# A change to a kernel

A Trainium2 kernel in Tile for eight cores. Each change is traced through the code before it is run; then its result is given, and at the end why.

## The inputs

From the reference program:

~~~python
D_MODEL = 1024
BATCH = 1
SEQ = 2048
DEPTH = 1
EPS = 1e-6
CONV_WIDTH = 4
MIX_WIDTH = 2 * D_MODEL
ATT_HEAD_DIM = 64
ATT_WIDTH = MIX_WIDTH // 4
ATT_HEADS = ATT_WIDTH // ATT_HEAD_DIM
Q_BLOCK = 128
SSD_HEAD_DIM = 64
SSD_WIDTH = MIX_WIDTH // 2
SSD_HEADS = SSD_WIDTH // SSD_HEAD_DIM
SSD_GROUPS = 2
SSD_STATE = 128
SSD_CHUNK = 128
SSD_CONV_DIM = SSD_WIDTH + 2 * SSD_GROUPS * SSD_STATE
DT_MIN = 0.001
DT_MAX = 0.1
LRU_WIDTH = MIX_WIDTH // 4
LRU_BLOCKS = 8
LRU_BLOCK_DIM = LRU_WIDTH // LRU_BLOCKS
LRU_C = 8.0
IN_SIZES = (ATT_WIDTH, ATT_WIDTH, ATT_WIDTH, ATT_WIDTH, ATT_HEADS,
            SSD_WIDTH, SSD_CONV_DIM, SSD_HEADS,
            LRU_WIDTH, LRU_WIDTH)
D_IN = sum(IN_SIZES)
kernel_name = 'hymba_fox_ssd_rglru_hybrid'
~~~

The reference program's inputs, by name, type and shape, before any split over the cores:

~~~text
x: bfloat16 [1, 2048, 1024]
norm_g: bfloat16 [1, 1024]
w_in: bfloat16 [1, 1024, 5656]
q_norm_g: bfloat16 [1, 64]
k_norm_g: bfloat16 [1, 64]
forget_b: bfloat16 [1, 8]
ssd_conv_w: bfloat16 [1, 4, 1536]
ssd_conv_b: bfloat16 [1, 1536]
ssd_dt_bias: bfloat16 [1, 16]
ssd_a_log: bfloat16 [1, 16]
ssd_d: bfloat16 [1, 16]
ssd_norm_g: bfloat16 [1, 1024]
lru_conv_w: bfloat16 [1, 4, 512]
lru_conv_b: bfloat16 [1, 512]
lru_w_a: bfloat16 [1, 8, 64, 64]
lru_b_a: bfloat16 [1, 512]
lru_w_x: bfloat16 [1, 8, 64, 64]
lru_b_x: bfloat16 [1, 512]
lru_lambda: bfloat16 [1, 512]
w_out: bfloat16 [1, 2048, 1024]
~~~

## The kernel

This version passes the check below.

~~~python
import math
import concourse.bass as bass
from concourse import mybir
from concourse.libnrt import PhysicalAddress, get_dma_mask_from_physical, logical_to_physical_core_id
AF = mybir.ActivationFunctionType
ALU = mybir.AluOpType
AX = mybir.AxisListType
BF = mybir.dt.bfloat16
F32 = mybir.dt.float32
GROUPS = [list(range(8))]
NEG = -30000.0
C_Q, C_K, C_V, C_ZA, C_F = 0, 512, 1024, 1536, 2048
C_ZS, C_XS, C_BC, C_DT, C_XL, C_ZL = 2056, 3080, 4104, 4616, 4632, 5144
def input_shard_spec():
    s = ("core_a", "core_b", "hbm")
    return {
        "forget_b": (None, s),
        "ssd_dt_bias": (None, s),
        "ssd_a_log": (None, s),
        "ssd_d": (None, s),
        "lru_conv_w": (None, None, s),
        "lru_conv_b": (None, s),
        "lru_w_a": (None, s, None, None),
        "lru_b_a": (None, s),
        "lru_w_x": (None, s, None, None),
        "lru_b_x": (None, s),
        "lru_lambda": (None, s),
    }
def kernel(tc, ins, outs):
    nc = tc.nc
    out = outs[0][0]
    from contextlib import ExitStack
    with ExitStack() as es:
        sb = es.enter_context(tc.sbuf_pool(name="sb", bufs=1))
        wk = es.enter_context(tc.sbuf_pool(name="wk", bufs=2))
        psG = es.enter_context(tc.psum_pool(name="psG", bufs=4))
        psS = es.enter_context(tc.psum_pool(name="psS", bufs=3))
        psV = es.enter_context(tc.psum_pool(name="psV", bufs=1))
        def gps(dt=F32):
            return psG.tile([128, 512 if dt == F32 else 1024], dt, name="g")
        def bcast(ap, shape):
            return ap.to_broadcast(shape)
        nosync = mybir.DependencyInfo(mybir.DependencyClass.NoSync, mybir.DependencyReason.DATA)
        sync = mybir.DependencyInfo(mybir.DependencyClass.Sync, mybir.DependencyReason.DATA)
        phase = {"gate": None, "ops": []}
        def act(out, in_, func, **kw):
            i = nc.scalar.activation(out=out, in_=in_, func=func, **kw)
            if func in (AF.Exp, AF.Ln, AF.Silu, AF.Tanh):
                if phase["gate"] is not None:
                    tc.add_manual_dep(i.ins, phase["gate"].ins.name, nosync, reason="table phase")
                phase["ops"].append(i)
            return i
        def table_gate(func):
            g = nc.scalar.preload_act_table_set(func)
            for o in phase["ops"]:
                tc.add_manual_dep(g.ins, o.ins.name, nosync, reason="table phase")
            phase["gate"], phase["ops"] = g, []
        table_gate("natural_log_exp_and_others")
        pid = nc.sync.partition_id()
        x_sb = sb.tile([128, 2, 1024], BF, name="x_sb")
        for t in range(2):
            for ph in range(2):
                nc.sync.dma_start(
                    out=x_sb[ph * 64:(ph + 1) * 64, t, :],
                    in_=ins["x"][0][bass.ds(pid * 64 + (t * 2 + ph) * 512, 64), :],
                )
        g_bc = sb.tile([128, 1024], BF, name="g_bc", tag="g_bc")
        nc.scalar.dma_start(out=g_bc[:], in_=ins["norm_g"][0:1, :].to_broadcast([128, 1024]))
        w_in = ins["w_in"][0].rearrange("(k p) c -> p k c", p=128)
        vlast = [None]
        def load_w(name, segs, width, after=None):
            w = sb.tile([128, 8, width], BF, name=name, tag=name)
            o = 0
            for base, n in segs:
                d = nc.sync.dma_start(out=w[:, :, o:o + n], in_=w_in[:, :, bass.ds(pid * n + base, n)])
                if after is not None:
                    tc.add_manual_dep(d.ins, after.ins.name, sync, reason="load order")
                o += n
            return w
        dma = nc.sync.dma_start
        def col(ap):
            return ap[:, :].rearrange("o c -> c o")
        cwT = ins["ssd_conv_w"][0].rearrange("k c -> c k")
        cbT = ins["ssd_conv_b"][:, :].rearrange("o c -> c o")
        small = lambda n, w, dt=BF: sb.tile([128, w], dt, name=n)
        W0 = load_w("W0", [(C_Q, 64), (C_K, 64)], 128)
        qkg = small("qkg", 1)
        dma(out=qkg[0:64, :], in_=col(ins["q_norm_g"]))
        dma(out=qkg[64:128, :], in_=col(ins["k_norm_g"]))
        WV = load_w("WV", [(C_V, 64), (C_F, 1), (C_DT, 2)], 67)
        b3 = small("b3", 3)
        dma(out=b3[:, 0:1], in_=ins["forget_b"][:, :].to_broadcast([128, 1]))
        dma(out=b3[:, 1:3], in_=ins["ssd_dt_bias"][:, :].to_broadcast([128, 2]))
        al = small("al", 2)
        dma(out=al[:], in_=ins["ssd_a_log"][:, :].to_broadcast([128, 2]))
        lam = small("lam", 1)
        dma(out=lam[64:128, :], in_=col(ins["lru_lambda"]))
        W2 = load_w("W2", [(C_BC, 64), (C_XL, 64)], 128)
        cw2 = small("cw2", 5)
        dma(out=cw2[0:64, 0:4], in_=cwT[bass.ds(pid * 64 + 1024, 64), :])
        dma(out=cw2[0:64, 4:5], in_=cbT[bass.ds(pid * 64 + 1024, 64), :])
        dma(out=cw2[64:128, 0:4], in_=ins["lru_conv_w"][0].rearrange("k c -> c k"))
        dma(out=cw2[64:128, 4:5], in_=col(ins["lru_conv_b"]))
        Wg = small("Wg", 128)
        dma(out=Wg[64:128, 0:64], in_=ins["lru_w_x"][0, 0])
        dma(out=Wg[64:128, 64:128], in_=ins["lru_w_a"][0, 0])
        bg = small("bg", 1)
        dma(out=bg[0:64, :], in_=col(ins["lru_b_x"]))
        dma(out=bg[64:128, :], in_=col(ins["lru_b_a"]))
        W1 = load_w("W1", [(C_XS, 128)], 128)
        cw1 = small("cw1", 5)
        dma(out=cw1[:, 0:4], in_=cwT[bass.ds(pid * 128, 128), :])
        dma(out=cw1[:, 4:5], in_=cbT[bass.ds(pid * 128, 128), :])
        dsk = small("dsk", 1)
        for h in range(2):
            dma(out=dsk[h * 64:(h + 1) * 64, :], in_=ins["ssd_d"][:, h:h + 1].to_broadcast([64, 1]))
        ng = small("ng", 8)
        dma(out=ng[:], in_=ins["ssd_norm_g"][0].rearrange("(r p) -> p r", p=128))
        def tri(name, keep, fill, base_val, mult, step, op):
            t = sb.tile([128, 128], BF, name=name)
            nc.gpsimd.memset(t[:], keep)
            nc.gpsimd.affine_select(out=t[:], in_=t[:], compare_op=op, fill=fill, base=base_val,
                                    pattern=[[step, 128]], channel_multiplier=mult)
            return t
        ident = tri("ident", 1.0, 0.0, 0, 1, -1, ALU.is_equal)
        qa = sb.tile([128, 2048], BF, name="qa")
        ka = sb.tile([128, 2048], BF, name="ka")
        vo = sb.tile([128, 16, 128], BF, name="vo")
        raw2 = sb.tile([128, 4 + 2048], BF, name="raw2", tag="raw2")
        raw1 = sb.tile([128, 4 + 2048], BF, name="raw1", tag="raw1")
        cpad = sb.tile([128, 16, 70], BF, name="cpad")
        wpad = [sb.tile([128, 4, 70], BF, name=f"wpad{i}") for i in range(2)]
        ones = sb.tile([128, 128], BF, name="ones")
        on512 = sb.tile([128, 128], BF, name="on512")
        blk = sb.tile([128, 128], BF, name="blk")
        onesf = sb.tile([128, 16], F32, name="onesf")
        fp = sb.tile([128, 2, 16], F32, name="fp")
        vm = nc.vector.memset
        vm(blk[:], 0.0)
        vm(blk[0:64, 0:64], 1.0 / 64)
        vm(blk[64:128, 64:128], 1.0 / 64)
        ONE2 = 1.0019378662109375
        vm(ones[:].bitcast(F32), ONE2)
        vm(on512[:], 0.25 / 512)
        vm(qa[64:69, :].bitcast(F32), ONE2)
        vm(cpad[:].rearrange("p c j -> p (c j)").bitcast(F32), ONE2)
        for i in range(2):
            vm(wpad[i][:].rearrange("p c j -> p (c j)").bitcast(F32), ONE2)
        vm(vo[:].bitcast(F32)[:, :, 32:64], ONE2)
        vm(raw2[:, 0:4], 0.0)
        vm(raw1[:, 0:4], 0.0)
        vm(Wg[0:64, :], 0.0)
        vm(onesf[:], 1.0)
        vm(fp[:, 1, 0:1], 0.0)
        ss = sb.tile([128, 2], F32, name="ss")
        rs = sb.tile([128, 2], F32, name="rs")
        xps = []
        for t in range(2):
            junk = wk.tile([128, 1024], BF, name="junk", tag="w2a")
            nc.scalar.activation(out=junk[:], in_=x_sb[:, t, :], func=AF.Square, accum_out=ss[:, t:t + 1])
            act(rs[:, t:t + 1], ss[:, t:t + 1], AF.Ln, scale=1.0 / 1024, bias=1e-6)
            act(rs[:, t:t + 1], rs[:, t:t + 1], AF.Exp, scale=-0.5)
            u = wk.tile([128, 1024], BF, name="u", tag="w2b")
            pt = gps(BF)
            for hh in range(2):
                sl = slice(hh * 512, (hh + 1) * 512)
                st = nc.vector.scalar_tensor_tensor(out=u[:, sl], in0=x_sb[:, t, sl], scalar=rs[:, t:t + 1],
                                               in1=g_bc[:, sl], op0=ALU.mult, op1=ALU.mult)
                if t == 1 and hh == 0:
                    tc.add_manual_dep(st.ins, xcopy.ins.name, nosync, reason="first piece first")
                for k in range(hh * 4, hh * 4 + 4):
                    nc.tensor.transpose(out=pt[:, k * 128:(k + 1) * 128], in_=u[:, k * 128:(k + 1) * 128],
                                        identity=ident[:])
            for ph in range(2):
                xp = sb.tile([128, 8, 64], BF, name=f"xp{t}{ph}", tag=f"xp{t}{ph}")
                src = pt[:].rearrange("p (k a i) -> p k a i", k=8, a=2)[:, :, ph, :]
                if ph == 0:
                    xcopy = nc.vector.tensor_copy(out=xp[:], in_=src)
                else:
                    nc.scalar.copy(out=xp[:], in_=src)
                xps.append(xp)
        uu = [sb.tile([128, 8, 8, 64], BF, name=f"uT{p}", tag="U", bufs=4) for p in range(4)]
        with tc.collective(replica_groups=GROUPS, shared_outs=[t[:] for t in uu], sems=4) as cc:
            incs = [cc.remote_dma_broadcast_einops(uu[p][:], xps[p][:], remote_sem=cc.sems[p],
                                                   repeat="R p k i -> S p k R i") for p in range(4)]
            for p in range(4):
                cc.wait_inc(cc.sems[p], incs[p], acquire=[uu[p][:]])
        uT = [t[:].rearrange("p k r i -> p k (r i)") for t in uu]
        R = slice(64, 128)
        tri_le = tri("tri_le", 1.0, 0.0, 0, -1, 1, ALU.is_ge)
        tri_gt = tri("tri_gt", 1.0, 0.0, 0, 1, -1, ALU.is_gt)
        maskS = tri("maskS", 0.0, NEG, 0, 1, -1, ALU.is_ge)
        maskT = tri("maskT", 0.0, NEG, 0, -1, 1, ALU.is_ge)
        qkgs = sb.tile([128, 1], F32, name="qkgs")
        pts = nc.gpsimd.tensor_scalar
        def pmul(o, i, c):
            pts(out=o, in0=i, scalar1=c, scalar2=1.0, op0=ALU.mult, op1=ALU.mult)
        pmul(qkgs[0:64, :], qkg[0:64, :], 0.125)
        pmul(qkgs[64:128, :], qkg[64:128, :], 1.0)
        cf2 = sb.tile([128, 5], F32, name="cf2")
        cf1 = sb.tile([128, 5], F32, name="cf1")
        nc.gpsimd.tensor_copy(out=cf2[:], in_=cw2[:])
        nc.gpsimd.tensor_copy(out=cf1[:], in_=cw1[:])
        cd2 = sb.tile([128, 4, 128], BF, name="cd2")
        sp4 = sb.tile([128, 2], F32, name="sp4")
        t_ab = sb.tile([128, 4], F32, name="t_ab")
        bgh = sb.tile([128, 1], F32, name="bgh")
        aexp = sb.tile([128, 2], F32, name="aexp")
        diagD = sb.tile([128, 128], BF, name="diagD")
        ngf = sb.tile([128, 8], F32, name="ngf")
        dskf = sb.tile([128, 1], F32, name="dskf")
        def late_params():
            act(t_ab[R, 0:1], lam[R, :], AF.Abs)
            act(t_ab[R, 1:2], t_ab[R, 0:1], AF.Exp, scale=-1.0)
            act(t_ab[R, 2:3], t_ab[R, 1:2], AF.Ln, bias=1.0)
            act(aexp[:], al[:], AF.Exp)
            pts(out=t_ab[R, 3:4], in0=lam[R, :], scalar1=-1.0, scalar2=0.0, op0=ALU.mult, op1=ALU.max)
            nc.gpsimd.tensor_tensor(out=t_ab[R, 3:4], in0=t_ab[R, 3:4], in1=t_ab[R, 2:3], op=ALU.add)
            pmul(sp4[R, 0:1], t_ab[R, 3:4], 4.0)
            pmul(sp4[R, 1:2], t_ab[R, 3:4], -4.0)
            pmul(aexp[:], aexp[:], -1.0)
        def later_params():
            for cd, cf in ((cd2, cf2),):
                for j in range(4):
                    pts(out=cd[:, j, :], in0=ident[:], scalar1=cf[:, j:j + 1], scalar2=1.0, op0=ALU.mult, op1=ALU.mult)
            pmul(bgh[:], bg[:], 0.5)
            pmul(dskf[:], dsk[:], 1.0)
            pmul(ngf[:], ng[:], 0.5)
            pts(out=diagD[:], in0=ident[:], scalar1=dskf[:], scalar2=1.0, op0=ALU.mult, op1=ALU.mult)
        post = [sb.tile([128, 1024], BF, name=f"post{h}") for h in range(2)]
        xsS = sb.tile([128, 2048], BF, name="xsS")
        szA = sb.tile([128, 2048], BF, name="szA")
        szS = sb.tile([128, 2048], BF, name="szS")
        z3 = sb.tile([128, 16, 3], F32, name="z3")
        def proj(W, b):
            ps = gps()
            for k in range(8):
                nc.tensor.matmul(ps[:], lhsT=W[:, k, :], rhs=uT[b][:, k, :], start=(k == 0), stop=(k == 7))
            return ps
        def rawproj(W, raw, b):
            ps = proj(W, b)
            nc.scalar.copy(out=raw[:, 4 + b * 512:4 + (b + 1) * 512], in_=ps[:])
        def xs_conv(b):
            ps = proj(W1, b)
            c0 = 4 + b * 512
            nc.scalar.copy(out=raw1[:, c0:c0 + 512], in_=ps[:])
            acc = wk.tile([128, 512], F32, name="acc", tag="w2a")
            nc.scalar.activation(out=acc[:], in_=ps[:], func=AF.Identity, scale=cf1[:, 3:4], bias=cf1[:, 4:5])
            for j in (1, 2, 3):
                nc.vector.scalar_tensor_tensor(out=(xsS[:, b * 512:(b + 1) * 512] if j == 3 else acc[:]),
                                               in0=raw1[:, c0 - j:c0 - j + 512], scalar=cf1[:, 3 - j:4 - j],
                                               in1=acc[:], op0=ALU.mult, op1=ALU.add)
        def conv(raw, cd, b):
            ps = gps()
            c0 = 4 + b * 512
            for j in range(4):
                nc.tensor.matmul(ps[:], lhsT=cd[:, 3 - j, :], rhs=raw[:, c0 - j:c0 - j + 512], start=(j == 0),
                                 stop=(j == 3))
            return ps
        qk_t = {}
        def qk_proj(b):
            ps = proj(W0, b)
            bs = slice(b * 512, (b + 1) * 512)
            sq = wk.tile([128, 512], BF, name="sq", tag="w1b")
            nc.scalar.activation(out=sq[:], in_=ps[:], func=AF.Square)
            qk_t[b] = ps, sq
        def qk_norm(b):
            ps, sq = qk_t[b]
            bs = slice(b * 512, (b + 1) * 512)
            p2 = gps()
            nc.tensor.matmul(p2[:], lhsT=blk[:], rhs=sq[:], start=True, stop=True)
            rq = wk.tile([128, 512], F32, name="rq", tag="w2b")
            act(rq[:], p2[:], AF.Ln, bias=1e-6)
            act(rq[:], rq[:], AF.Exp, scale=-0.5)
            nc.vector.scalar_tensor_tensor(out=qa[0:64, bs], in0=ps[0:64, :], scalar=qkgs[0:64, :], in1=rq[0:64, :],
                                           op0=ALU.mult, op1=ALU.mult)
            nc.vector.scalar_tensor_tensor(out=ka[0:64, bs], in0=ps[R, :], scalar=qkgs[R, :], in1=rq[R, :],
                                           op0=ALU.mult, op1=ALU.mult)
        def v_proj(b):
            ps = gps()
            pv = ps[:, 0:268].rearrange("p (t c) -> p t c", t=4)
            for t in range(4):
                for k in range(8):
                    nc.tensor.matmul(pv[:, t, :], lhsT=uT[b][:, k, t * 128:(t + 1) * 128], rhs=WV[:, k, :],
                                     start=(k == 0), stop=(k == 7))
            vlast[0] = nc.scalar.copy(out=vo[:, b * 4:(b + 1) * 4, 0:64], in_=pv[:, :, 0:64])
            nc.vector.tensor_tensor(out=z3[:, b * 4:(b + 1) * 4, :], in0=pv[:, :, 64:67],
                                    in1=b3[:].unsqueeze(1).to_broadcast([128, 4, 3]), op=ALU.add)
        for b in range(4):
            qk_proj(b)
            v_proj(b)
            qk_norm(b)
            if b == 1:
                late_params()
                rawproj(W2, raw2, 0)
                xs_conv(0)
                W4 = load_w("W4", [(C_ZA, 64), (C_ZL, 64)], 128, after=vlast[0])
                W3 = load_w("W3", [(C_ZS, 128)], 128)
        rawproj(W2, raw2, 1)
        xs_conv(1)
        nc.vector.tensor_scalar(out=z3[:, :, 0:1], in0=z3[:, :, 0:1], scalar1=-1.0, scalar2=None, op0=ALU.mult)
        e3 = sb.tile([128, 16, 3], F32, name="e3")
        act(e3[:], z3[:], AF.Abs)
        act(e3[:], e3[:], AF.Exp, scale=-1.0)
        act(e3[:], e3[:], AF.Ln, bias=1.0)
        sp3 = sb.tile([128, 16, 3], F32, name="sp3")
        nc.vector.scalar_tensor_tensor(out=sp3[:], in0=z3[:], scalar=0.0, in1=e3[:], op0=ALU.max, op1=ALU.add)
        adt = sb.tile([128, 16, 2], BF, name="adt")
        nc.vector.tensor_tensor(out=adt[:], in0=sp3[:, :, 1:3], in1=aexp[:].unsqueeze(1).to_broadcast([128, 16, 2]),
                                op=ALU.mult)
        adf = adt[:].rearrange("p c h -> p (c h)")
        adx = sb.tile([128, 16, 2, 64], BF, name="adx")
        nc.gpsimd.tensor_copy(out=adx[:], in_=adt[:].unsqueeze(3).to_broadcast([128, 16, 2, 64]))
        segs = []
        for b in range(4):
            seg = sb.tile([128, 4, 2, 128], BF, name="seg", tag="seg", bufs=2)
            nc.gpsimd.tensor_tensor(out=seg[:].rearrange("p c h s -> p (c h) s"),
                                    in0=tri_gt[:].unsqueeze(1).to_broadcast([128, 8, 128]),
                                    in1=adf[:, b * 8:(b + 1) * 8].unsqueeze(2).to_broadcast([128, 8, 128]),
                                    op=ALU.mult)
            segs.append(seg)
        def split(dst_hi, dst_lo, src, tmp):
            nc.vector.tensor_copy(out=dst_hi, in_=src)
            nc.vector.tensor_tensor(out=tmp, in0=src, in1=dst_hi, op=ALU.subtract)
            nc.vector.tensor_copy(out=dst_lo, in_=tmp)
        nc.vector.tensor_copy(out=fp[:, 0, :], in_=sp3[:, :, 0])
        nc.vector.tensor_tensor_scan(out=fp[:, 1, 1:16], data0=onesf[:, 0:15], data1=fp[:, 0, 0:15], initial=0.0,
                                     op0=ALU.mult, op1=ALU.add)
        fh = sb.tile([128, 2, 16], BF, name="fh")
        fl = sb.tile([128, 2, 16], BF, name="fl")
        ft = sb.tile([128, 2, 16], F32, name="ft")
        split(fh[:], fl[:], fp[:], ft[:])
        pc = gps()
        nc.tensor.matmul(pc[:, 0:16], lhsT=tri_le[:], rhs=fh[:, 0, :], start=True, stop=False)
        nc.tensor.matmul(pc[:, 0:16], lhsT=tri_le[:], rhs=fl[:, 0, :], start=False, stop=False)
        nc.tensor.matmul(pc[:, 0:16], lhsT=ones[:], rhs=fh[:, 1, :], start=False, stop=False)
        nc.tensor.matmul(pc[:, 0:16], lhsT=ones[:], rhs=fl[:, 1, :], start=False, stop=True)
        c1 = sb.tile([128, 16], F32, name="c1")
        c2 = sb.tile([128, 16], F32, name="c2")
        nc.vector.tensor_copy(out=c1[:], in_=pc[:, 0:16])
        nc.vector.tensor_copy(out=cpad[:, :, 66], in_=c1[:])
        nc.vector.tensor_tensor(out=c2[:], in0=c1[:], in1=cpad[:, :, 66], op=ALU.subtract)
        nc.vector.tensor_copy(out=cpad[:, :, 67], in_=c2[:])
        nc.vector.tensor_tensor(out=c1[:], in0=c2[:], in1=cpad[:, :, 67], op=ALU.subtract)
        nc.vector.tensor_copy(out=cpad[:, :, 68], in_=c1[:])
        for b in range(4):
            pr = gps()
            for t in range(4):
                nc.tensor.matmul(pr[0:69, t * 128:(t + 1) * 128], lhsT=cpad[:, b * 4 + t, 0:69], rhs=ident[:],
                                 start=True, stop=True)
            nc.scalar.copy(out=ka[64:69, b * 512:(b + 1) * 512], in_=pr[64:69, :])
        pd = gps()
        nc.tensor.matmul(pd[:, 0:32], lhsT=tri_gt[:], rhs=adf, start=True, stop=True)
        nc.tensor.matmul(pd[:, 32:64], lhsT=ones[:], rhs=adf, start=True, stop=True)
        dec = sb.tile([128, 2, 16, 2], F32, name="dec")
        act(dec[:].rearrange("p a c h -> p (a c h)"), pd[:, 0:64], AF.Exp)
        dtd = sb.tile([128, 16, 2], F32, name="dtd")
        nc.vector.tensor_tensor(out=dtd[:], in0=sp3[:, :, 1:3], in1=dec[:, 0], op=ALU.mult)
        mxs = {}
        def att_max(b, ts):
            if b not in mxs:
                mxs[b] = wk.tile([128, 4, 4], F32, name="mx"), wk.tile([128, 4], F32, name="nw")
                if b < 3:
                    nc.vector.memset(mxs[b][0][:], -3.0e38)
            mx, nw = mxs[b]
            for t in ts:
                q0 = (b * 4 + t) * 128
                for j in range(b + 1):
                    w = 512 if j < b else (t + 1) * 128
                    ps = psS.tile([128, 512], F32, name="s")
                    nc.tensor.matmul(ps[:, 0:w], lhsT=qa[0:69, q0:q0 + 128], rhs=ka[0:69, j * 512:j * 512 + w],
                                     start=True, stop=(j < b), skip_group_check=True)
                    if j == b:
                        nc.tensor.matmul(ps[:, w - 128:w], lhsT=ident[:], rhs=maskS[:], start=False, stop=True,
                                         skip_group_check=True)
                    nc.vector.tensor_reduce(out=mx[:, t, j:j + 1], in_=ps[:, 0:w], axis=AX.X, op=ALU.max)
            if ts[-1] != 3:
                return
            nc.vector.tensor_reduce(out=nw[:], in_=mx[:], axis=AX.X, op=ALU.max, negate=True)
            wp = wpad[b % 2]
            nc.vector.tensor_scalar(out=nw[:], in0=nw[:], scalar1=2.0, scalar2=None, op0=ALU.add)
            nc.vector.tensor_copy(out=wp[:, :, 64], in_=nw[:])
            nc.vector.tensor_tensor(out=wp[:, :, 65], in0=nw[:], in1=wp[:, :, 64], op=ALU.subtract)
            pw = gps()
            for t in range(4):
                nc.tensor.matmul(pw[0:69, t * 128:(t + 1) * 128], lhsT=wp[:, t, 0:69], rhs=ident[:], start=True, stop=True)
            nc.scalar.copy(out=qa[64:66, b * 512:(b + 1) * 512], in_=pw[64:66, :])
        E = sb.tile([128, 2048], BF, name="E")
        sE = sb.tile([128, 16, 2, 128], BF, name="sE", tag="sE")
        def decay(b):
            pe = gps()
            for c in range(4):
                nc.tensor.matmul(pe[:, c * 128:(c + 1) * 128],
                                 lhsT=adx[:, b * 4 + c].rearrange("p h e -> p (h e)"),
                                 rhs=tri_le[:], start=True, stop=True)
            act(E[:, b * 512:(b + 1) * 512], pe[:], AF.Exp)
            for i in range(2):
                pg = gps()
                for j in range(4):
                    nc.tensor.matmul(pg[:, j * 128:(j + 1) * 128], lhsT=segs[b][:, i * 2 + j // 2, j % 2, :], rhs=tri_le[:],
                                     start=True, stop=True)
                cc0 = b * 4 + i * 2
                act(sE[:, cc0:cc0 + 2].rearrange("p c h s -> p (c h s)"), pg[:], AF.Exp)
        rawproj(W2, raw2, 2)
        xs_conv(2)
        decay(0)
        att_max(0, (0, 1, 2, 3))
        rawproj(W2, raw2, 3)
        xs_conv(3)
        decay(1)
        att_max(1, (0, 1, 2, 3))
        decay(2)
        att_max(2, (0, 1, 2, 3))
        decay(3)
        later_params()
        table_gate("silu_and_others")
        tr = [sb.tile([128, 1024], F32, name=f"tr{h}") for h in range(2)]
        th = [sb.tile([128, 1024], F32, name=f"th{h}") for h in range(2)]
        ixc = [sb.tile([128, 1024], BF, name=f"ixc{h}") for h in range(2)]
        pgrp = nc.sync.snap(pid // 4)
        BC = sb.tile([128, 2, 2048], BF, name="BC", tag="BC")
        BT, CT = BC[:, 0, :], BC[:, 1, :]
        def bc_proj(b):
            h, a = divmod(b, 2)
            cs = slice(a * 512, (a + 1) * 512)
            bs = slice(b * 512, (b + 1) * 512)
            ps = conv(raw2, cd2, b)
            act(post[h][0:64, cs], ps[0:64, :], AF.Silu, bias=cf2[0:64, 4:5])
            nc.scalar.activation(out=post[h][R, cs], in_=ps[R, :], func=AF.Identity, bias=cf2[R, 4:5])
        bc_last = [None]
        def bc_exchange():
            e = sb.tile([128, 8, 1024], BF, name="ev", tag="ev")
            with tc.collective(replica_groups=GROUPS, shared_outs=[e[:]], sems=4) as cc:
                for b in range(4):
                    h, a = divmod(b, 2)
                    bc_proj(b)
                    cs = slice(a * 512, (a + 1) * 512)
                    dst = e[h * 64:(h + 1) * 64, :, cs]
                    inc = cc.remote_dma_broadcast_einops(dst, post[h][0:64, cs], remote_sem=cc.sems[b],
                                                         repeat="R p f -> S p R f")
                    cc.wait_inc(cc.sems[b], inc, acquire=[dst])
            for h in range(2):
                hs = slice(h * 1024, (h + 1) * 1024)
                eh = e[h * 64:(h + 1) * 64]
                for j in range(2):
                    js = slice(j * 64, (j + 1) * 64)
                    nc.sync.dma_start(out=BT[js, hs], in_=eh[:, bass.ds(pgrp * 2 + j, 1), :])
                    bc_last[0] = nc.sync.dma_start(out=CT[js, hs], in_=eh[:, bass.ds(pgrp * 2 + 4 + j, 1), :])
        def lru_gates(b):
            h, a = divmod(b, 2)
            cs = slice(a * 512, (a + 1) * 512)
            gp = psV.tile([128, 512], F32, name="pv")
            nc.tensor.matmul(gp[:], lhsT=Wg[:], rhs=post[h][:, cs], start=True, stop=True)
            ti = wk.tile([128, 512], BF, name="ti", tag="w1b")
            act(ti[R, :], gp[0:64, :], AF.Tanh, scale=0.5, bias=bgh[0:64, :])
            act(tr[h][R, cs], gp[R, :], AF.Tanh, scale=0.5, bias=bgh[R, :])
            act(th[h][R, cs], tr[h][R, cs], AF.Tanh, scale=sp4[R, 0:1], bias=sp4[R, 0:1])
            nc.vector.scalar_tensor_tensor(out=ixc[h][R, cs], in0=ti[R, :], scalar=1.0, in1=post[h][R, cs],
                                           op0=ALU.add, op1=ALU.mult)
        def xs_silu(b):
            bs = slice(b * 512, (b + 1) * 512)
            act(xsS[:, bs], xsS[:, bs], AF.Silu)
        def z_proj(W, dst, b):
            ps = proj(W, b)
            t = wk.tile([128, 512], BF, name="zt", tag="w1a")
            act(t[:], ps[:], AF.Tanh, scale=0.5)
            nc.vector.scalar_tensor_tensor(out=dst[:, b * 512:(b + 1) * 512], in0=t[:], scalar=1.0, in1=ps[:],
                                           op0=ALU.add, op1=ALU.mult)
        Sall = sb.tile([128, 17, 128], BF, name="Sall", tag="raw1")
        nc.gpsimd.memset(Sall[:, 0, :], 0.0)
        xpad = [sb.tile([128, 4, 2, 128], BF, name=f"xpad{i}") for i in range(2)]
        for i in range(2):
            nc.gpsimd.memset(xpad[i][:], 0.0)
        mixS = [sb.tile([128, 8, 2, 64], BF, name=f"mixS{h}", tag=f"xp0{h}") for h in range(2)]
        mixA = [sb.tile([128, 8, 2, 64], BF, name=f"mixA{h}", tag=f"xp1{h}") for h in range(2)]
        recvS = [sb.tile([128, 8, 128], BF, name=f"recvS{h}", tag=("W2", "W1")[h]) for h in range(2)]
        recvA = [sb.tile([128, 8, 128], BF, name=f"recvA{h}", tag=("W4", "W3")[h]) for h in range(2)]
        ssd_t = {}
        def ssd_a(b):
            c4 = slice(b * 4, (b + 1) * 4)
            pcb = psS.tile([128, 512], F32, name="s")
            for c in range(4):
                cc_ = slice((b * 4 + c) * 128, (b * 4 + c + 1) * 128)
                nc.tensor.matmul(pcb[:, c * 128:(c + 1) * 128], lhsT=BT[:, cc_], rhs=CT[:, cc_], start=True, stop=True)
            CB = wk.tile([128, 4, 128], BF, name="CB", tag="w1b")
            nc.vector.tensor_tensor(out=CB[:], in0=pcb[:].rearrange("p (c l) -> p c l", c=4),
                                    in1=tri_le[:].unsqueeze(1).to_broadcast([128, 4, 128]), op=ALU.mult)
            M = wk.tile([128, 4, 2, 128], BF, name="M")
            for hh in range(2):
                nc.vector.tensor_tensor(out=M[:, :, hh, :], in0=sE[:, c4, hh, :], in1=CB[:], op=ALU.mult)
            ptx = psS.tile([128, 1024], BF, name="s")
            for c in range(4):
                cc_ = slice((b * 4 + c) * 128, (b * 4 + c + 1) * 128)
                nc.tensor.transpose(out=ptx[:, c * 128:(c + 1) * 128], in_=xsS[:, cc_], identity=ident[:])
                nc.tensor.transpose(out=ptx[:, 512 + c * 128:512 + (c + 1) * 128], in_=BT[:, cc_], identity=ident[:])
            Bt = wk.tile([128, 4, 128], BF, name="Bt")
            nc.scalar.copy(out=Bt[:].rearrange("p c n -> p (c n)"), in_=ptx[:, 512:1024])
            px = ptx[:, 0:512].rearrange("p (c h e) -> p c h e", c=4, h=2)
            xp_ = xpad[b % 2]
            for hh in range(2):
                nc.vector.tensor_tensor(out=xp_[:, :, hh, hh * 64:(hh + 1) * 64], in0=px[:, :, hh, :],
                                        in1=sp3[:, c4, 1 + hh].unsqueeze(2).to_broadcast([128, 4, 64]), op=ALU.mult)
            xd = wk.tile([128, 4, 2, 64], BF, name="xd")
            nc.vector.tensor_tensor(out=xd[:], in0=px, in1=dtd[:, c4, :].unsqueeze(3).to_broadcast([128, 4, 2, 64]),
                                    op=ALU.mult)
            ssd_t[b] = (M, Bt, xp_, xd)
        def ssd_b(b):
            h, a = divmod(b, 2)
            bs = slice(b * 512, (b + 1) * 512)
            M, Bt, xp_, xd = ssd_t[b]
            pst = gps()
            for c in range(4):
                nc.tensor.matmul(pst[:, c * 128:(c + 1) * 128], lhsT=Bt[:, c, :],
                                 rhs=xd[:, c].rearrange("p h e -> p (h e)"), start=True, stop=True)
            for c in range(4):
                cg = b * 4 + c
                for hh in range(2):
                    e = slice(hh * 64, (hh + 1) * 64)
                    nc.vector.scalar_tensor_tensor(out=Sall[:, cg + 1, e], in0=Sall[:, cg, e],
                                                   scalar=dec[:, 1, cg, hh:hh + 1],
                                                   in1=pst[:, c * 128 + hh * 64:c * 128 + (hh + 1) * 64],
                                                   op0=ALU.mult, op1=ALU.add)
            po = gps()
            for c in range(4):
                cg = b * 4 + c
                nc.tensor.matmul(po[:, c * 128:(c + 1) * 128], lhsT=Sall[:, cg, :], rhs=CT[:, cg * 128:(cg + 1) * 128],
                                 start=True, stop=True)
            t1 = wk.tile([128, 512], F32, name="t1")
            nc.vector.tensor_tensor(out=t1[:], in0=po[:], in1=E[:, bs], op=ALU.mult)
            py = gps()
            for c in range(4):
                cg = b * 4 + c
                o = py[:, c * 128:(c + 1) * 128]
                nc.tensor.matmul(o, lhsT=diagD[:], rhs=xsS[:, cg * 128:(cg + 1) * 128], start=True, stop=False)
                for hh in range(2):
                    nc.tensor.matmul(o, lhsT=xp_[:, c, hh, :], rhs=M[:, c, hh, :], start=False, stop=(hh == 1))
            t2 = wk.tile([128, 512], BF, name="t2")
            nc.vector.tensor_tensor(out=t2[:], in0=py[:], in1=t1[:], op=ALU.add)
            nc.vector.tensor_tensor(out=mixS[h][:, :, a, :], in0=t2[:].rearrange("p (s i) -> p s i", s=8),
                                    in1=szS[:, bs].rearrange("p (s i) -> p s i", s=8), op=ALU.mult)
        lprev = sb.tile([128, 1], F32, name="lprev")
        def lru_a(h):
            av, m2 = tr[h], th[h]
            act(av[R, :], tr[h][R, :], AF.Exp, scale=sp4[R, 1:2], bias=sp4[R, 1:2])
            a2 = sb.tile([128, 1024], F32, name="a2", tag="raw2")
            nc.gpsimd.tensor_tensor(out=a2[R, :], in0=av[R, :], in1=av[R, :], op=ALU.mult)
            nc.vector.scalar_tensor_tensor(out=m2[R, :], in0=a2[R, :], scalar=1.0, in1=m2[R, :],
                                           op0=ALU.add, op1=ALU.mult)
        def lru_b(h):
            m2 = th[h]
            act(m2[R, :], m2[R, :], AF.Ln, bias=1e-18)
            act(m2[R, :], m2[R, :], AF.Exp, scale=0.5, bias=-math.log(4.0))
            if h == 0:
                nc.vector.memset(m2[R, 0:1], 0.25)
            nc.vector.tensor_tensor(out=m2[R, :], in0=m2[R, :], in1=ixc[h][R, :], op=ALU.mult)
        def lru_c(h):
            hs = slice(h * 1024, (h + 1) * 1024)
            hv = sb.tile([128, 1024], F32, name="hv", tag="raw2")
            nc.vector.tensor_tensor_scan(out=hv[R, :], data0=tr[h][R, :], data1=th[h][R, :],
                                         initial=(0.0 if h == 0 else lprev[R, :]), op0=ALU.mult, op1=ALU.add)
            if h == 0:
                nc.vector.tensor_copy(out=lprev[R, :], in_=hv[R, 1023:1024])
            nc.vector.tensor_tensor(out=mixA[h][R].rearrange("p s a i -> p a s i"),
                                    in0=hv[R, :].rearrange("p (a s i) -> p a s i", a=2, s=8),
                                    in1=szA[R, hs].rearrange("p (a s i) -> p a s i", a=2, s=8), op=ALU.mult)
        att_t = {}
        def att(b, k0=0, k1=None, pool=None):
            if k0 == 0:
                att_t[b] = psV.tile([128, 512], F32, name="pv") if pool is None else gps()
            pv = att_t[b]
            n = 4 * b + 4
            for kt in range(k0, n if k1 is None else k1):
                q0 = max(0, kt - 4 * b) * 128
                ps = psS.tile([128, 512], F32, name="s")
                diag = kt >= 4 * b
                nc.tensor.matmul(ps[:, q0:512], lhsT=ka[0:69, kt * 128:(kt + 1) * 128],
                                 rhs=qa[0:69, b * 512 + q0:(b + 1) * 512], start=True, stop=not diag,
                                 skip_group_check=True)
                if diag:
                    nc.tensor.matmul(ps[:, q0:q0 + 128], lhsT=ident[:], rhs=maskT[:], start=False, stop=True,
                                     skip_group_check=True)
                P = wk.tile([128, 512], BF, name="P", bufs=3)
                act(P[:, q0:512], ps[:, q0:512], AF.Exp)
                nc.tensor.matmul(pv[:, q0:512], lhsT=vo[:, kt, :], rhs=P[:, q0:512], start=(kt == 0),
                                 stop=(kt == n - 1), skip_group_check=True)
        def att_out(b, keep):
            pv = att_t[b]
            bs = slice(b * 512, (b + 1) * 512)
            rl = wk.tile([128, 512], F32, name="rl")
            if keep:
                nc.scalar.copy(out=rl[0:64, :], in_=pv[64:128, :])
            else:
                act(rl[0:64, :], pv[64:128, :], AF.Ln)
            pz = wk.tile([64, 512], F32, name="pz", tag="w2a")
            nc.vector.tensor_tensor(out=pz[:], in0=pv[0:64, :], in1=szA[0:64, bs], op=ALU.mult)
            att_t[b] = rl, pz, keep
        def att_fin(b):
            h, a = divmod(b, 2)
            rl, pz, keep = att_t[b]
            if keep:
                act(rl[0:64, :], rl[0:64, :], AF.Ln)
            act(rl[0:64, :], rl[0:64, :], AF.Exp, scale=-1.0, bias=-math.log(2.0))
            nc.vector.tensor_tensor(out=mixA[h][0:64, :, a, :], in0=pz[:].rearrange("p (s i) -> p s i", s=8),
                                    in1=rl[0:64, :].rearrange("p (s i) -> p s i", s=8), op=ALU.mult)
        def a2a(dst, src):
            with tc.collective(replica_groups=GROUPS, shared_outs=[dst[:]], sems=1) as cc:
                (recv,) = cc.sems
                inc = cc.remote_dma_broadcast_einops(dst[:], src[:].rearrange("p s a i -> p s (a i)"),
                                                     remote_sem=recv, rearrange="R p S f -> S p R f")
                cc.wait_inc(recv, inc, acquire=[dst[:]])
        wo = []
        w_out = ins["w_out"][0]
        def wdma(**kw):
            d = nc.sync.dma_start(**kw)
            tc.add_manual_dep(d.ins, bc_last[0].ins.name, nosync, reason="after the exchange")
        def load_wo():
            for i in range(4):
                w = sb.tile([128, 4, 1024], BF, name=f"wo{i}", tag="U", bufs=4)
                if i < 2:
                    wdma(out=w[:], in_=w_out[512 + i * 512:1024 + i * 512].rearrange("(r p) d -> p r d", p=128))
                else:
                    j = i - 2
                    wdma(out=w[0:64], in_=w_out[j * 256:(j + 1) * 256].rearrange("(r p) d -> p r d", p=64))
                    wdma(out=w[64:128],
                                        in_=w_out[1536 + j * 256:1536 + (j + 1) * 256].rearrange("(r p) d -> p r d", p=64))
                wo.append(w)
        xn = [sb.tile([128, 8, 128], BF, name=f"xn{h}", tag=("W0", "xn1")[h]) for h in range(2)]
        def ssd_norm(h):
            sq = wk.tile([128, 8, 128], BF, name="sq2", tag="M")
            nc.vector.tensor_tensor(out=sq[:], in0=recvS[h][:], in1=recvS[h][:], op=ALU.mult)
            pn = gps()
            for g in range(2):
                for r in range(4):
                    nc.tensor.matmul(pn[:, g * 128:(g + 1) * 128], lhsT=on512[:], rhs=sq[:, g * 4 + r, :],
                                     start=(r == 0), stop=(r == 3))
            rn = wk.tile([128, 2, 128], F32, name="rn", tag="t1")
            rb = wk.tile([128, 2, 128], BF, name="rb")
            act(rn[:].rearrange("p g f -> p (g f)"), pn[:, 0:256], AF.Ln, bias=1e-6)
            act(rb[:], rn[:], AF.Exp, scale=-0.5)
            for r in range(8):
                nc.vector.scalar_tensor_tensor(out=xn[h][:, r, :], in0=recvS[h][:, r, :], scalar=ngf[:, r:r + 1],
                                               in1=rb[:, r // 4], op0=ALU.mult, op1=ALU.mult)
        def gather(cc, sem, dst):
            for arm in tc.SwitchCoreId([mybir.EngineType.Pool]):
                r = arm.logical % 8
                phys = [logical_to_physical_core_id(arm.logical - r + i, arm.node_id_4) for i in range(8)]
                masks = [get_dma_mask_from_physical(p, phys[0]) for p in phys]
                if r:
                    d = PhysicalAddress.from_phys(phys[0], node_id=arm.node_id_4)
                    cc.remote_dma(dst[:, r, :], dst[:, 0, :], remote_sem=sem, pid=d.pnc, routing_id=d.rid,
                                  dma_engine_mask=masks[r])
                else:
                    cc.wait_entry_barrier(synchronizes=[dst[:, 1:8, :]])
                    cc.wait_inc(sem, sum(m.bit_count() for m in masks[1:]), acquire=[dst[:, 1:8, :]])
        def a2a_in(cc, sem, dst, src):
            inc = cc.remote_dma_broadcast_einops(dst[:], src[:].rearrange("p s a i -> p s (a i)"),
                                                 remote_sem=sem, rearrange="R p S f -> S p R f")
            cc.wait_inc(sem, inc, acquire=[dst[:]])
        out4 = out.rearrange("(h a r i) d -> h a i r d", h=2, a=2, r=8)
        PIECES = {1: [(0, 512), (512, 512)], 0: [(0, 512), (512, 256), (768, 256)]}
        def outproj(h):
            for n, (c0, w) in enumerate(PIECES[h]):
                ns = slice(c0, c0 + w)
                po = gps()
                for r in range(8):
                    nc.tensor.matmul(po[:, 0:w], lhsT=xn[h][:, r, :], rhs=wo[r // 4][:, r % 4, ns], start=(r == 0),
                                     stop=False)
                for r in range(8):
                    nc.tensor.matmul(po[:, 0:w], lhsT=recvA[h][:, r, :], rhs=wo[2 + r // 4][:, r % 4, ns], start=False,
                                     stop=(r == 7))
                nc.vector.tensor_tensor(out=ogs[h][n][:, 0, :], in0=po[:, 0:w], in1=x_sb[:, h, ns], op=ALU.add)
        def send(cc, h):
            for n, (c0, w) in enumerate(PIECES[h]):
                ns = slice(c0, c0 + w)
                og = ogs[h][n]
                gather(cc, cc.sems[2 + (1 - h) * 2 + n], og)
                with tc.If(pid == 0):
                    for a in range(2):
                        nc.sync.dma_start(out=out4[h, a, :, :, ns], in_=og[a * 64:(a + 1) * 64])
        bc_exchange()
        for b in range(4):
            xs_silu(b)
        att_max(3, (0, 1, 2, 3))
        table_gate("exp_and_others")
        z_proj(W4, szA, 3)
        z_proj(W3, szS, 0)
        ssd_a(0)
        att(3, 0, 4)
        z_proj(W3, szS, 1)
        ssd_a(1)
        ssd_b(0)
        lru_gates(0)
        lru_gates(1)
        lru_a(0)
        att(3, 4, 8)
        z_proj(W4, szA, 2)
        ssd_a(2)
        ssd_b(1)
        a2a(recvS[0], mixS[0])
        att(3, 8, 12)
        z_proj(W3, szS, 2)
        lru_gates(2)
        lru_gates(3)
        lru_a(1)
        att(3, 12, 16)
        att_out(3, True)
        z_proj(W3, szS, 3)
        ssd_a(3)
        ssd_b(2)
        att(2, 0, 4)
        z_proj(W4, szA, 0)
        ssd_b(3)
        a2a(recvS[1], mixS[1])
        att(2, 4, 8)
        z_proj(W4, szA, 1)
        load_wo()
        att(2, 8, 12)
        att_out(2, True)
        table_gate("natural_log_exp_and_others")
        for h in range(2):
            lru_b(h)
            lru_c(h)
        og01 = sb.tile([128, 2, 8, 512], BF, name="og01", tag="ev")
        og2 = sb.tile([128, 8, 512], BF, name="og2", tag="sE")
        og3 = sb.tile([128, 2, 8, 256], BF, name="og3", tag="BC")
        ogs = {1: [og01[:, 0], og01[:, 1]], 0: [og2[:], og3[:, 0], og3[:, 1]]}
        with tc.collective(replica_groups=GROUPS, shared_outs=[recvA[0][:], recvA[1][:]] +
                           [g[:, 1:8, :] for h in (1, 0) for g in ogs[h]], sems=7) as cc:
            att_fin(3)
            att_fin(2)
            a2a_in(cc, cc.sems[0], recvA[1], mixA[1])
            att(1)
            att_out(1, False)
            att_fin(1)
            ssd_norm(1)
            ssd_norm(0)
            outproj(1)
            att(0, pool=1)
            att_out(0, False)
            att_fin(0)
            a2a_in(cc, cc.sems[1], recvA[0], mixA[0])
            send(cc, 1)
            outproj(0)
            send(cc, 0)
~~~

## The check

Each version is built for the chip and then run in the instruction-level simulator with its race detector on. The run must end, and the outputs must be finite and agree with the reference within bounds. A version can fail by a data race, a semaphore race, a deadlock, NaN or inf, wrong values, a read of memory that it has not written, or a refusal by the build. The simulator fills memory that was never written with NaN and refuses most reads of bytes that still belong to an earlier tile. Tile gives a tile its slot at its first write; tiles of one tag take their slots in the order in which the code first writes them, while other ready work may be reordered; a deadlock over slots is found when the kernel is built. The race detector takes semaphore waits and drains, with what follows from them, as order. Queue order serves between TensorE's matmuls and transposes, except in the row-tile case below; on another engine it does not order a compute instruction's write after an earlier compute instruction's read, whatever the distance. It also counts as data races, when nothing orders them, two engines on one PSUM bank and 32-partition quadrant, reads included; two matmuls from different row tiles of one tiling mode into one bank and quadrant; and two Pool instructions in which different Q7 cores both read or both write the same 16 partitions, the cores being counted from each operand's start partition. A wait on an engine's compute instruction covers its earlier compute instructions. Most reads of SBUF or PSUM bytes last written under another tensor's name are refused, padding included.

## Change 1, to the kernel above

~~~diff
--- before.py
+++ after.py
@@ -291,11 +291,12 @@
             v_proj(b)
             qk_norm(b)
             if b == 1:
+                W4 = load_w("W4", [(C_ZA, 64), (C_ZL, 64)], 128, after=vlast[0])
+                W3 = load_w("W3", [(C_ZS, 128)], 128)
+            if b == 2:
                 late_params()
                 rawproj(W2, raw2, 0)
-                xs_conv(0)
-                W4 = load_w("W4", [(C_ZA, 64), (C_ZL, 64)], 128, after=vlast[0])
-                W3 = load_w("W3", [(C_ZS, 128)], 128)
+        xs_conv(0)
         rawproj(W2, raw2, 1)
         xs_conv(1)
         nc.vector.tensor_scalar(out=z3[:, :, 0:1], in0=z3[:, :, 0:1], scalar1=-1.0, scalar2=None, op0=ALU.mult)
@@ -330,7 +331,7 @@
         fl = sb.tile([128, 2, 16], BF, name="fl")
         ft = sb.tile([128, 2, 16], F32, name="ft")
         split(fh[:], fl[:], fp[:], ft[:])
-        pc = gps()
+        pc = psS.tile([128, 512], F32, name="s")
         nc.tensor.matmul(pc[:, 0:16], lhsT=tri_le[:], rhs=fh[:, 0, :], start=True, stop=False)
         nc.tensor.matmul(pc[:, 0:16], lhsT=tri_le[:], rhs=fl[:, 0, :], start=False, stop=False)
         nc.tensor.matmul(pc[:, 0:16], lhsT=ones[:], rhs=fh[:, 1, :], start=False, stop=False)
@@ -344,12 +345,12 @@
         nc.vector.tensor_tensor(out=c1[:], in0=c2[:], in1=cpad[:, :, 67], op=ALU.subtract)
         nc.vector.tensor_copy(out=cpad[:, :, 68], in_=c1[:])
         for b in range(4):
-            pr = gps()
+            pr = psS.tile([128, 512], F32, name="s")
             for t in range(4):
                 nc.tensor.matmul(pr[0:69, t * 128:(t + 1) * 128], lhsT=cpad[:, b * 4 + t, 0:69], rhs=ident[:],
                                  start=True, stop=True)
             nc.scalar.copy(out=ka[64:69, b * 512:(b + 1) * 512], in_=pr[64:69, :])
-        pd = gps()
+        pd = psS.tile([128, 512], F32, name="s")
         nc.tensor.matmul(pd[:, 0:32], lhsT=tri_gt[:], rhs=adf, start=True, stop=True)
         nc.tensor.matmul(pd[:, 32:64], lhsT=ones[:], rhs=adf, start=True, stop=True)
         dec = sb.tile([128, 2, 16, 2], F32, name="dec")
@@ -401,17 +402,21 @@
                                      start=True, stop=True)
                 cc0 = b * 4 + i * 2
                 act(sE[:, cc0:cc0 + 2].rearrange("p c h s -> p (c h s)"), pg[:], AF.Exp)
-        rawproj(W2, raw2, 2)
-        xs_conv(2)
         decay(0)
         att_max(0, (0, 1, 2, 3))
+        rawproj(W2, raw2, 2)
+        att_max(1, (0, 1))
+        decay(1)
+        att_max(1, (2, 3))
+        xs_conv(2)
+        att_max(2, (0,))
+        decay(2)
+        att_max(2, (1,))
         rawproj(W2, raw2, 3)
+        decay(3)
+        att_max(2, (2,))
         xs_conv(3)
-        decay(1)
-        att_max(1, (0, 1, 2, 3))
-        decay(2)
-        att_max(2, (0, 1, 2, 3))
-        decay(3)
+        att_max(2, (3,))
         later_params()
         table_gate("silu_and_others")
         tr = [sb.tile([128, 1024], F32, name=f"tr{h}") for h in range(2)]
@@ -434,6 +439,8 @@
                 for b in range(4):
                     h, a = divmod(b, 2)
                     bc_proj(b)
+                    if b:
+                        att_max(3, (b - 1,))
                     cs = slice(a * 512, (a + 1) * 512)
                     dst = e[h * 64:(h + 1) * 64, :, cs]
                     inc = cc.remote_dma_broadcast_einops(dst, post[h][0:64, cs], remote_sem=cc.sems[b],
@@ -680,60 +687,59 @@
         bc_exchange()
         for b in range(4):
             xs_silu(b)
-        att_max(3, (0, 1, 2, 3))
+        att_max(3, (3,))
         table_gate("exp_and_others")
+        z_proj(W3, szS, 0)
         z_proj(W4, szA, 3)
-        z_proj(W3, szS, 0)
+        lru_gates(0)
         ssd_a(0)
         att(3, 0, 4)
         z_proj(W3, szS, 1)
+        lru_gates(1)
         ssd_a(1)
         ssd_b(0)
-        lru_gates(0)
-        lru_gates(1)
         lru_a(0)
         att(3, 4, 8)
-        z_proj(W4, szA, 2)
+        z_proj(W3, szS, 2)
+        lru_gates(2)
         ssd_a(2)
         ssd_b(1)
         a2a(recvS[0], mixS[0])
+        lru_gates(3)
+        z_proj(W4, szA, 2)
+        lru_a(1)
         att(3, 8, 12)
-        z_proj(W3, szS, 2)
-        lru_gates(2)
-        lru_gates(3)
-        lru_a(1)
-        att(3, 12, 16)
-        att_out(3, True)
         z_proj(W3, szS, 3)
+        z_proj(W4, szA, 0)
         ssd_a(3)
         ssd_b(2)
-        att(2, 0, 4)
-        z_proj(W4, szA, 0)
+        z_proj(W4, szA, 1)
+        att(3, 12, 16)
+        load_wo()
+        table_gate("natural_log_exp_and_others")
         ssd_b(3)
         a2a(recvS[1], mixS[1])
-        att(2, 4, 8)
-        z_proj(W4, szA, 1)
-        load_wo()
-        att(2, 8, 12)
-        att_out(2, True)
-        table_gate("natural_log_exp_and_others")
-        for h in range(2):
-            lru_b(h)
-            lru_c(h)
+        lru_b(0)
+        att_out(3, False)
+        lru_b(1)
+        lru_c(0)
+        att_fin(3)
+        lru_c(1)
         og01 = sb.tile([128, 2, 8, 512], BF, name="og01", tag="ev")
         og2 = sb.tile([128, 8, 512], BF, name="og2", tag="sE")
         og3 = sb.tile([128, 2, 8, 256], BF, name="og3", tag="BC")
         ogs = {1: [og01[:, 0], og01[:, 1]], 0: [og2[:], og3[:, 0], og3[:, 1]]}
         with tc.collective(replica_groups=GROUPS, shared_outs=[recvA[0][:], recvA[1][:]] +
                            [g[:, 1:8, :] for h in (1, 0) for g in ogs[h]], sems=7) as cc:
-            att_fin(3)
+            att(2, pool=1)
+            att_out(2, False)
             att_fin(2)
             a2a_in(cc, cc.sems[0], recvA[1], mixA[1])
+            ssd_norm(1)
+            ssd_norm(0)
             att(1)
             att_out(1, False)
             att_fin(1)
-            ssd_norm(1)
-            ssd_norm(0)
             outproj(1)
             att(0, pool=1)
             att_out(0, False)
~~~

### Trace

1. The diff, hunk by hunk.
 - Hunk 1: `W4`/`W3` loads are issued at `b == 1`; `late_params` and `rawproj(W2, raw2, 0)` move to `b == 2`; `xs_conv(0)` moves after the loop.
 - Hunks 2 and 3: `pc`, four `pr` and `pd` move from tag "g" (4 banks) to tag "s" (3 banks).
 - Hunk 4: `rawproj`, `xs_conv`, `decay` and `att_max` are interleaved; tags "mx", "nw", "g", "s", "seg", "w2a".
 - Hunk 5: `att_max(3, 0..2)` runs inside the `bc_exchange` collective.
 - Hunk 6: `lru_gates`, `z_proj`, `ssd_*`, `att` are reordered; `att_out(3, True)` becomes `att_out(3, False)` after the natural-log gate; `att(2)` moves whole into the last collective with `pool=1`; `ssd_norm` moves ahead of `att(1)`. Tags "pv" (psV, 1 bank), "g", "w1b", "w2a", "raw2", "rl".

2. Hunk 1. `vlast[0]` at `b == 1` is the copy in `v_proj(1)`, set before `load_w` reads it, and `load_w` hangs its DMA on that copy. `late_params` writes `aexp`, `sp4`; the first reader is `adt`, after the loop. `xs_conv(0)` reads `raw1[:, 4 - j:...]`, whose columns 0..3 come from `vm(raw1[:, 0:4], 0.0)`; `xs_conv(1)` reads the tail of block 0, written by `xs_conv(0)` before it. All readers still follow their writers.

3. Hunks 2 and 3. `psS.tile([128, 512], F32, name="s")` is one 2 KiB bank, as `gps()` gave. Slots go pc 0, pr 1, 2, 0, 1, pd 2; each is drained by a copy or Exp that depends on nothing later. `pc` accumulates in columns 0:16 from `start=True` to `stop=True` with no other group in that bank. This closes.

4. Hunk 4. Does any strip of `att_max` read `qa` or `ka` too early? `qa[0:64]` and `ka[0:64]` are complete after the loop, `ka[64:69]` after the `pr` copies, and `qa[64:69]` starts from the memset. `att_max(1, (0, 1))` creates `mxs[1]`; `(2, 3)` reaches the `ts[-1] != 3` test and finishes. `att_max(2, ...)` runs (0), (1), (2), (3), so the finish runs once. `xs_conv(2)` and `xs_conv(3)` keep their order on `raw1`. "seg" tiles are already created in order and `decay(0..3)` still consumes 0, 1, 2, 3.

5. Hunk 5. `mxs[3]` takes the slot of `mxs[1]` (bufs=2), which was finished before `att_max(2)` began. For `b == 3` the memset is skipped, but j = 0..3 fills all four columns of `mx[:, t]`; t = 3 comes from the later `att_max(3, (3,))`, ahead of the whole-tile reduce. No activation with a table is added by these calls: the only ScalarE work in `att_max` is the `nc.scalar.copy` after the `ts[-1] != 3` test, and these calls return at that test. Nothing here blocks the gates.

6. Hunk 6, the "pv" tag. `psV` has `bufs=1`, and both `lru_gates` (`gp = psV.tile(..., name="pv")`) and `att` with `pool=None` (`att_t[b] = psV.tile(..., name="pv")`) use it. First writes in the new order: gp(0) in `lru_gates(0)`, pv(3) in `att(3, 0, 4)`, gp(1) in `lru_gates(1)`, gp(2), gp(3), and last pv(1) in `att(1)`. `att(2, pool=1)`, with `pool` not None, takes `gps()`.
 So gp(1) gets the bank only when pv(3) is released, and pv(3) is released only after its last reader. Its readers are in `att_out(3, False)`: `act(rl[0:64, :], pv[64:128, :], AF.Ln)` and the `pz` multiply.

7. Could that be harmless, as an earlier holder that simply finishes first? In the previous order the same sharing existed: pv(3), then gp(0)..gp(3), with `att_out(3, True)`. There the reader was `nc.scalar.copy(out=rl[0:64, :], in_=pv[64:128, :])`, a plain copy that never enters `phase["ops"]` and takes no gate. The gp tiles could wait until it was done. The changed flag removes exactly that, so the Ln's dependencies decide.

8. The gates. `act` with Ln adds a dependency on `phase["gate"]`. At `att_out(3, False)` the latest gate is `table_gate("natural_log_exp_and_others")`, issued after `load_wo()`. `table_gate` makes that preload depend on every op in `phase["ops"]`, which collects all Exp, Ln, Silu, Tanh issued through `act` since the "exp_and_others" gate. `lru_gates(1)`, `(2)`, `(3)` all lie in between, and each calls `act(ti[R, :], gp[0:64, :], AF.Tanh, ...)`, so their Tanh are in the list.
 The dependencies are NoSync, but they are still edges for the scheduler: the preload cannot be placed before those Tanh, nor the Ln before the preload, on the one ScalarE queue.

9. The chain written out:
 - Ln of `att_out(3)` comes after the natural-log preload (`phase["gate"]`).
 - The preload comes after Tanh of `lru_gates(1)` (`phase["ops"]`).
 - That Tanh reads gp(1), so it comes after the matmul `nc.tensor.matmul(gp[:], lhsT=Wg[:], ...)`.
 - That matmul is gp(1)'s first write and needs the single "pv" bank, held by pv(3).
 - pv(3) is released after the Ln of `att_out(3)` reads it.
 This is a closed cycle. Could gp(1) be written before pv(3)? No: one tag's first writes keep code order, and `att(3, 0, 4)` stands before `lru_gates(1)`. Could there be a second bank? `psG` 4 + `psS` 3 + `psV` 1 fill the 8 banks per partition that the Trainium skill gives for PSUM, and the pool says `bufs=1`.

10. A related effect through "w1b" (bufs=2): first writes go ti(0), CB(0), ti(1), CB(1), ti(2), ... ti(1) is written by the Tanh stuck in step 9, so CB(1) and `ssd_a(1)` stall behind it too. This adds to the stall and is no separate escape.

11. The remaining places. "raw2" after raw2: a2(0), a2(1), hv(0), hv(1), with `lru_c(0)` reading hv(0) before hv(1) is written, and `lprev` copied first. `szA` blocks 0 and 1 are projected before `lru_c(0)`, and 2 and 3 before `lru_c(1)`. `load_wo` follows the last `proj`, so the "U" tiles have no later readers. `ssd_norm(1)` follows `a2a(recvS[1], mixS[1])`. "rl": `att_fin(3)` precedes `att_out(2)`. None fails ahead of step 9.

12. Weighing: the cycle rests on printed lines only, holds on every schedule, and arises when slots are assigned, so before any value is computed. A data race or wrong value would need a run that never starts. The forecast is a deadlock over the "pv" slot, found at build.

Verdict before the run: it deadlocks (chance of passing: 3 in 100).

### Result

The version deadlocked.

~~~text
concourse.bass_interp.DeadlockException: Deadlock detected!
Tile pv_1117 (needed by I-1118, InstMatmult from kernel.py::460) is waiting for a slot of tag 'pv' (without tag= or offset=, a tile's tag is its name) of pool 'psV' (bufs=1); all of that tag's slots are held by pv_1084.
Tile s_1370 (needed by I-1371, InstMatmult from kernel.py::501) is waiting for a slot of tag 's' (without tag= or offset=, a tile's tag is its name) of pool 'psS' (bufs=3); all of that tag's slots are held by s_1124, s_1228, s_1360.
If the tiles on a line above must be live at the same time, raise bufs= for their tag or give some of them another tag.
Core 0, ins I-1120, InstActivation from kernel.py::47 deadlocked waiting for instruction I-1118, InstMatmult from kernel.py::460 to complete in instruction I-1120
Core 0, ins I-1121, InstActivation from kernel.py::47 deadlocked waiting for instruction I-1118, InstMatmult from kernel.py::460 to complete in instruction I-1121
Core 0, ins I-1121, InstActivation from kernel.py::47 deadlocked waiting for instruction I-1120, InstActivation from kernel.py::47 to start in instruction I-1121
Core 0, ins I-1122, InstActivation from kernel.py::47 deadlocked waiting for instruction I-1121, InstActivation from kernel.py::47 to complete in instruction I-1122
Core 0, ins I-1123, InstTensorScalarPtr from kernel.py::465 deadlocked waiting for instruction I-1120, InstActivation from kernel.py::47 to complete in instruction I-1123
Core 0, ins I-1130, InstTensorTensor from kernel.py::493 deadlocked waiting for instruction I-1120, InstActivation from kernel.py::47 to start in instruction I-1130
Core 0, ins I-1132, InstTensorTensor from kernel.py::497 deadlocked waiting for instruction I-1130, InstTensorTensor from kernel.py::493 to complete in instruction I-1132
Core 0, ins I-1133, InstTensorTensor from kernel.py::497 deadlocked waiting for instruction I-1130, InstTensorTensor from kernel.py::493 to complete in instruction I-1133
[cut]
~~~

## Trying a fix

Step 9 found it: pv_1117 is gp(1), first written by I-1118 at kernel.py::460, and pv_1084 is pv(3). Step 10's "w1b" stall likely leaves pcb(1) to pcb(3) as s_1124, s_1228, s_1360. A repair must take gp off "pv"; restoring the copy leaves "s" full before `att(3, 12, 16)`.

~~~diff
--- before.py
+++ after.py
@@ -457,5 +457,5 @@
             h, a = divmod(b, 2)
             cs = slice(a * 512, (a + 1) * 512)
-            gp = psV.tile([128, 512], F32, name="pv")
+            gp = gps()
             nc.tensor.matmul(gp[:], lhsT=Wg[:], rhs=post[h][:, cs], start=True, stop=True)
             ti = wk.tile([128, 512], BF, name="ti", tag="w1b")
~~~

The single "pv" bank then holds only pv(3) and later pv(1), so no Tanh waits for the Ln, and "w1b" and "s" drain in code order. The new load is on "g": gp dies within `lru_gates`, and the projections and `ssd_b` tiles are equally brief, so four banks suffice; all 8 stay in use. What remains is a race or wrong value in the reordered code that the deadlock hid. Chance of passing: 80 in 100.

The patched version passed the check.

The run confirms that the patched version builds and agrees in the simulator; it was not run on a chip. The patch cures the fault, and the new order is that of the "g" tag: its first writes in code order and the waits for its slots. It moves gp off the bank that it shared with pv(3): gp now shares "g" with the projections and, as the forecast leaves out, pv(2) and pv(0). The try's "A repair must take gp off "pv"" is too strict: `att(3, ...)` on `gps()` throughout would also part the two, though it was not run. That a restored copy would still fail is untested, and the "s" names are inferred. No hunk was tested alone.

## Why change 1 failed

The deciding rule is `bufs=1` on `psV` together with first writes of a tag in code order: a holder must not need, for its last read, anything that waits for a later tile of that tag. Before the change all four gp tiles came after pv(3), and `att(3, 12, 16)` and the ungated copy of `att_out(3, True)` stood before `ssd_a(3)` and the natural-log gate, so pv(3) could always be finished and released.

On a chip. The build stops while the instructions are being ordered, so no program exists and nothing reaches a chip.

The trace in hindsight. Step 6 decided it, and step 9 wrote out a valid cycle. Step 7 is too narrow: "The changed flag removes exactly that, so the Ln's dependencies decide" leaves out that `att(3, 12, 16)` also moved behind `ssd_a(3)`, so with the copy kept the three "s" banks would likely still close a cycle (not run). Step 10 holds but stops short: the stalled `CB` tiles lead on to the message's second line, three held "s" slots. The patched version passed with gp off "pv" and the new order kept, which bears out the "pv" order of steps 6 and 9; the Ln end of step 9 lies in the cut part of the message. No second fault showed.

To carry over. When work is reordered around a one-buffer tag, list that tag's first writes in the new order and check that each holder's last reader, with its table-gate edges and the slots its remaining matmuls need, does not depend on a later tile of the same tag.
